# A change to a kernel

A Trainium2 kernel in Tile. Each change is traced through the code before it is run; then its result is given, and at the end why.

## The inputs

From the reference program:

~~~python
D_MODEL = 1024
BATCH = 1
SEQ = 2048
DEPTH = 1
GLA_HEADS = 4
GLA_WIDTH = 512
GLA_DV = GLA_WIDTH // GLA_HEADS
GLA_DK = GLA_DV // 2
GLA_KEY = GLA_HEADS * GLA_DK
GATE_RANK = 16
GATE_NORMALIZER = 16.0
GLA_CHUNK = 64
SG_GROUPS = 4
SG_WIDTH = 512
SG_CH = SG_WIDTH // SG_GROUPS
SG_CHUNK = 128
MIX_WIDTH = GLA_WIDTH + SG_WIDTH
D_FF = -(-8 * D_MODEL // (3 * 256)) * 256
NORM_EPS = 1e-5
W_Q = GLA_KEY
W_K = GLA_KEY
W_V = GLA_WIDTH
W_GLR = GATE_RANK
W_GOUT = GLA_WIDTH
W_SU = SG_WIDTH
W_SV = SG_WIDTH
IN_COLS = W_Q + W_K + W_V + W_GLR + W_GOUT + W_SU + W_SV
SPLITS = (W_Q,
          W_Q + W_K,
          W_Q + W_K + W_V,
          W_Q + W_K + W_V + W_GLR,
          W_Q + W_K + W_V + W_GLR + W_GOUT,
          W_Q + W_K + W_V + W_GLR + W_GOUT + W_SU)
kernel_name = "gla_sgu_parallel_hybrid_block"
_first_inputs = setup_inputs
_narrow_inputs = setup_inputs
~~~

The reference program's inputs, by name, type and shape:

~~~text
x: float32 [1, 2048, 1024]
norm1_w: float32 [1, 1024]
w_in: float32 [1, 1024, 2576]
w_gate_up: float32 [1, 16, 256]
b_gate_up: float32 [1, 256]
gla_norm_w: float32 [1, 128]
sg_ln_w: float32 [1, 4, 128]
sg_ln_b: float32 [1, 4, 128]
sg_w_s: float32 [1, 4, 128, 128]
sg_b_s: float32 [1, 4, 128]
w_out: float32 [1, 1024, 1024]
norm2_w: float32 [1, 1024]
w_ffn_gate: float32 [1, 1024, 2816]
w_ffn_up: float32 [1, 1024, 2816]
w_ffn_down: float32 [1, 2816, 1024]
final_norm_w: float32 [1024]
~~~

## The kernel

This version passes the check below. Parts that the changes do not touch are left out, as marked.

~~~python
from contextlib import ExitStack
import concourse.bass as bass
import concourse.tile as tile
from concourse import mybir
from concourse.masks import make_identity
from concourse._compat import with_exitstack
F32 = mybir.dt.float32
F32R = mybir.dt.float32r
I32 = mybir.dt.int32
BF16 = mybir.dt.bfloat16
AF = mybir.ActivationFunctionType
ALU = mybir.AluOpType
P = 128
D = 1024
T = 2048
NB = 512
TT = NB // P
KD = D // P
HEADS = 4
DK = 64
DV = 128
RANK = 16
CH = 64
DFF = 2816
NF = DFF // P
EPS = 1e-5
C_V, C_GLR, C_GOUT, C_SU, C_SV = 512, 1024, 1040, 1552, 2064
@with_exitstack
def hybrid_block(ctx, tc, x, norm1_w, w_in, w_gate_up, b_gate_up, gla_norm_w, sg_ln_w, sg_ln_b,
                 sg_w_s, sg_b_s, w_out, norm2_w, w_ffn_gate, w_ffn_up, w_ffn_down, final_norm_w, out):
    nc = tc.nc
    x2, o2 = x[0], out[0]
    w_in, w_out, w_g, w_u, w_d = w_in[0], w_out[0], w_ffn_gate[0], w_ffn_up[0], w_ffn_down[0]
    const = ctx.enter_context(tc.tile_pool(name="const", bufs=1))
    big = ctx.enter_context(tc.tile_pool(name="big", bufs=16))
    rawp = ctx.enter_context(tc.tile_pool(name="rawp", bufs=3))
    wp = ctx.enter_context(tc.tile_pool(name="wp", bufs=8))
    nwp = ctx.enter_context(tc.tile_pool(name="nwp", bufs=2))
    tp = ctx.enter_context(tc.tile_pool(name="tp", bufs=7))
    sm = ctx.enter_context(tc.tile_pool(name="sm", bufs=4))
    psp = ctx.enter_context(tc.tile_pool(name="psp", bufs=8, space=bass.MemoryType.PSUM))
    dram = ctx.enter_context(tc.tile_pool(name="dram", bufs=1, space=bass.MemoryType.DRAM))
    def ps():
        return psp.tile([P, 512], F32, name="ps", tag="ps")
    def bigt(dt, name):
        return big.tile([P, 4, 512], dt, name=name, tag="big")
    def tpt(name, dt=F32):
        return tp.tile([P, 512], dt, name=name, tag="tp")
    def f32(ap):
        return ap.bitcast(F32)
    bg = []
    def tick():
        for g in list(bg):
            if next(g, bg) is bg:
                bg.remove(g)
    def finish(g):
        while g in bg:
            if next(g, bg) is bg:
                bg.remove(g)
    def start(g):
        bg.append(g)
        return g
    half = const.tile([P, 4], F32, name="half")
    nc.vector.memset(half, -0.5)
    ident = const.tile([P, P], F32, name="ident")
    make_identity(nc, ident)
    def norm_w(w):
        t = nwp.tile([P, D], F32, name="nw", tag="nw")
        nc.sync.dma_start(t, w.partition_broadcast(P))
        return t
    def split(hi, lo, src):
        nc.scalar.copy(hi, src)
        nc.vector.tensor_tensor(lo, src, f32(hi), ALU.subtract)
    def view(pool, dt, name, a, b):
        t = pool.tile([P, 1024], dt, name=name, tag="slot")
        return t[:, :a * b].rearrange("p (a b) -> p a b", b=b)
    def load_w(srcs, a, b):
        raw = view(rawp, F32, "raw", a, b)
        o = 0
        for s in srcs:
            nc.sync.dma_start(raw[:, :, o:o + s.shape[2]], s)
            o += s.shape[2]
        hi, lo = view(wp, F32R, "whi", a, b), view(wp, F32R, "wlo", a, b)
        split(hi, lo, raw)
        return hi, lo
    def mm3(o, l, r, first, last):
        (lh, ll), (rh, rl) = l, r
        nc.tensor.matmul(o, lhsT=ll, rhs=rh, start=first, stop=False)
        nc.tensor.matmul(o, lhsT=lh, rhs=rl, start=False, stop=False)
        nc.tensor.matmul(o, lhsT=lh, rhs=rh, start=False, stop=last)
    def rsq(dst, ss, n, k):
        nc.vector.tensor_scalar(dst, ss, 1.0 / n, EPS, ALU.mult, ALU.add)
        nc.gpsimd.tensor_tensor(dst, dst, half[:, :k], ALU.pow)
    def row_rstd(src):
        junk = tp.tile([P, D], BF16, name="junk", tag="tp")
        st = sm.tile([P, 2], F32, name="st")
        nc.scalar.activation(junk, src, AF.Square, accum_out=st[:, 0:1])
        rsq(st[:, 1:2], st[:, 0:1], D, 1)
        return st[:, 1:2]
    class Act:
        def __init__(self, nk, name):
            self.nk = nk
            n = (nk + 3) // 4
            self.hi = [bigt(F32R, f"{name}h{i}") for i in range(n)]
            self.lo = [bigt(F32R, f"{name}l{i}") for i in range(n)]
        def __call__(self, k, a=0, b=NB):
            return self.hi[k // 4][:, k % 4, a:b], self.lo[k // 4][:, k % 4, a:b]
        def row(self, k, n=1):
            s = slice(k % 4, k % 4 + n)
            return self.hi[k // 4][:, s, :], self.lo[k // 4][:, s, :]
        def put(self, i, t, src):
            s = slice(t * P, (t + 1) * P)
            split(self.hi[i][:, :, s], self.lo[i][:, :, s], src.rearrange("p (a b) -> p a b", b=P))
    def row_tiles(u):
        return [u[t // 2].rearrange("p a b -> p (a b)")[:, (t % 2) * D:(t % 2 + 1) * D] for t in range(TT)]
    def norm_prep(src, w, xs=None):
        if xs is None:
            xs = rawp.tile([P, D], F32, name="xs", tag="slot")
        nc.vector.scalar_tensor_tensor(xs, src, row_rstd(src), w, ALU.mult, ALU.mult)
        return xs
    def norm_put(put, t, xs):
        for i in range(2):
            pt = ps()
            for k in range(4):
                nc.tensor.transpose(pt[:, k * P:(k + 1) * P], xs[:, (4 * i + k) * P:(4 * i + k + 1) * P], ident)
            put(i, t, pt)
    def dma_x(src, blk, ts=range(TT), hx=None):
        hx = hx or row_tiles([bigt(F32, f"hx{i}") for i in range(2)])
        for t in ts:
            r = blk * NB + t * P
            nc.sync.dma_start(hx[t], src[r:r + P, :])
        return hx
    def norm_rows(hx, put, w, xs=None):
        u = bigt(F32, "xsu").rearrange("p (c a) b -> p c (a b)", c=2)
        if xs is None:
            yield
            xs = norm_prep(hx[0], w, u[:, 0])
        for t in range(TT):
            nxt = norm_prep(hx[t + 1], w, u[:, (t + 1) % 2]) if t + 1 < TT else None
            yield
            norm_put(put, t, xs)
            xs = nxt
    def tok_load(w, col_list, k0, kk):
        return load_w([w[k0 * P:(k0 + kk) * P, c0:c0 + c].rearrange("(k p) c -> p k c", p=P) for c0, c in col_list], kk,
                      sum(c for _, c in col_list))
    def tok_group(w, col_list, act, ks=2, order=None, outer=False, done=None, before=None, ws=None, hook=None, pre=None):
        n = sum(c for _, c in col_list)
        order = order or list(range(0, act.nk, ks))
        acc = [None] * TT
        def load(k0):
            return tok_load(w, col_list, k0, min(ks, act.nk - k0))
        def products(t, k0, hi, lo):
            if acc[t] is None:
                acc[t] = ps()
            for j in range(hi.shape[1]):
                mm3(acc[t][:, :n], act(k0 + j, t * P, (t + 1) * P), (hi[:, j, :], lo[:, j, :]),
                    k0 == order[0] and j == 0, k0 == order[-1] and j == hi.shape[1] - 1)
        if outer:
            ws = ws or [load(k0) for k0 in order]
            for t in range(TT):
                for k0, (hi, lo) in zip(order, ws):
                    if hook:
                        hook(t, k0)
                    products(t, k0, hi, lo)
                done(t, acc[t])
                tick()
        else:
            for k0 in order:
                if before and k0 in before:
                    finish(before[k0])
                hi, lo = pre.pop(k0) if pre and k0 in pre else load(k0)
                for t in range(TT):
                    products(t, k0, hi, lo)
                    if k0 == order[-1]:
                        done(t, acc[t])
                tick()
    def col_load(w, c0):
        return [load_w([w[k0 * P:(k0 + 4) * P, c0:c0 + 2 * P].rearrange("(k p) c -> p k c", p=P)], 4, 2 * P) for k0 in (0, 4)]
    def col_pair(ws, act, a=0, b=NB):
        acc = [ps(), ps()]
        for i, (hi, lo) in enumerate(ws):
            for k in range(4):
                for c in range(2):
                    cs = slice(c * P, (c + 1) * P)
                    mm3(acc[c][:, :b - a], (hi[:, k, cs], lo[:, k, cs]), act(4 * i + k, a, b), i + k == 0, i == 1 and k == 3)
            tick()
        return acc
    hx = dma_x(x2, 0, [0])
    n1w = norm_w(norm1_w[0])
    xs0 = norm_prep(hx[0], n1w)
    first_cols = [(C_SV, 256), (C_GLR, RANK)]
    first_w = [tok_load(w_in, first_cols, k0, min(3, KD - k0)) for k0 in range(0, KD, 3)]
    dma_x(x2, 0, range(1, TT), hx)
    nT = Act(KD, "nT")
    g_n1 = norm_rows(hx, nT.put, n1w, xs0)
    next(g_n1)
    next(g_n1)
    start(g_n1)
    gnw = const.tile([P, DV], F32, name="gnw")
    nc.sync.dma_start(gnw, gla_norm_w[0].partition_broadcast(P))
    carry = const.tile([P, NB // CH, CH], F32, name="carry")
    nc.vector.memset(carry, 1.0)
    nc.vector.memset(carry[:, :, 0:1], 0.0)
    ones = tpt("ones")[:, :P]
    nc.vector.memset(ones, 1.0)
    keep = const.tile([P, P], F32, name="keep")
    nc.gpsimd.affine_select(keep, ones, [[1, P]], ALU.is_ge, 0.0, base=0, channel_multiplier=-1)
    nc.vector.memset(keep[0:CH, CH:P], 0.0)
    keep_i = keep.bitcast(I32)
    hd = dram.tile([T, D], F32, name="hd")
    ad = [dram.tile([7, NF // 2, P, NB], F32, name=f"ad{i}") for i in range(2)]
    td = dram.tile([4, NF // 2, P, 512], F32, name="td")
    bd = dram.tile([2, P, 4, NB], F32, name="bd")
    LR = 96
    wup = const.tile([LR, 2 * P], F32R, name="wup")
    glr = const.tile([P, TT, LR], F32, name="glr")
    nc.gpsimd.memset(glr, 0.0)
    wsT = const.tile([P, 4, P], F32, name="wsT")
    sgb = const.tile([P, 4, P], F32, name="sgb")
    cols = const.tile([P, 6], F32, name="cols")
    bgc, lnwc = cols[:, 0:2], cols[:, 2:6]
    def constants():
        wraw = tpt("wupraw")
        nc.gpsimd.memset(wraw[:LR, :2 * P], 0.0)
        for r in range(3):
            nc.sync.dma_start(wraw[32 * r:32 * r + RANK, :2 * P], w_gate_up[0])
        nc.scalar.copy(wup, wraw[:LR, :2 * P])
        nc.vector.tensor_tensor(wup[64:LR], wraw[64:LR, :2 * P], f32(wup[64:LR]), ALU.subtract)
        vecs = tpt("vecs")[:6, :P]
        nc.sync.dma_start(vecs[0:2], b_gate_up.rearrange("o (t p) -> (o t) p", p=P))
        nc.sync.dma_start(vecs[2:6], sg_ln_w[0])
        lnb_bc = tp.tile([P, 4, P], F32, name="lnb_bc", tag="tp")
        bs_bc = tp.tile([1, 4, P], F32, name="bs_bc", tag="tp")
        nc.sync.dma_start(lnb_bc, sg_ln_b[0].partition_broadcast(P))
        nc.sync.dma_start(bs_bc, sg_b_s[0].unsqueeze(0))
        raws = []
        for i in range(2):
            wraw = tpt("wraw").rearrange("p (a b) -> p a b", b=P)
            for j in range(2):
                nc.sync.dma_start(wraw[:, 2 * j], sg_w_s[0, 2 * i + j])
                nc.gpsimd.affine_select(wraw[:, 2 * j + 1], wraw[:, 2 * j], [[-1, P]], ALU.is_ge, 0.0, base=0, channel_multiplier=1)
                raws.append(wraw[:, 2 * j + 1])
        yield
        pv = ps()
        nc.tensor.transpose(pv[:, :6], vecs, ident[:6, :6])
        nc.vector.tensor_copy(cols, pv[:, :6])
        pw = ps()
        for g in range(4):
            nc.tensor.transpose(pw[:, g * P:(g + 1) * P], raws[g], ident)
        nc.vector.tensor_copy(wsT, pw.rearrange("p (a b) -> p a b", b=P))
        yield
        pb = ps()
        for g in range(4):
            o = pb[:, g * P:(g + 1) * P]
            nc.tensor.matmul(o, lhsT=lnb_bc[:, g, :], rhs=wsT[:, g, :], start=True, stop=False)
            nc.tensor.matmul(o, lhsT=ones[0:1, :], rhs=bs_bc[:, g, :], start=False, stop=True)
        nc.vector.tensor_copy(sgb, pb.rearrange("p (a b) -> p a b", b=P))
    def down_sums():
        for j in range(NF // 2):
            raw, t = bigt(F32, "wdraw"), bigt(F32, "wdt")
            for c in range(2):
                nc.sync.dma_start(raw[:, 2 * c:2 * c + 2].rearrange("p l d -> p (l d)"), w_d[(2 * j + c) * P:(2 * j + c + 1) * P, :])
            b11, b12, b21, b22 = (raw[:, i] for i in range(4))
            nc.vector.tensor_tensor(t[:, 0], b12, b11, ALU.subtract)
            nc.vector.tensor_tensor(t[:, 1], b22, t[:, 0], ALU.subtract)
            nc.vector.tensor_tensor(t[:, 2], b22, b12, ALU.subtract)
            nc.vector.tensor_tensor(t[:, 3], b21, t[:, 1], ALU.subtract)
            nc.sync.dma_start(td[:, j].rearrange("m p d -> p m d"), t)
            for _ in range(4):
                yield
    start(constants())
    start(down_sums())
    def mix(blk, nT, first_w, s0, s1):
        sv = bigt(F32, "sv")
        glrT = tp.tile([LR, NB], F32R, name="glrT", tag="tp")
        def first_done(t, acc):
            g = glr[:, t]
            hi = sm.tile([P, RANK], F32R, name="glrhi")
            nc.scalar.copy(hi, acc[:, 256:256 + RANK])
            nc.vector.tensor_copy(g[:, 0:RANK], f32(hi))
            nc.vector.tensor_copy(g[:, 64:64 + RANK], f32(hi))
            nc.vector.tensor_tensor(g[:, 32:32 + RANK], acc[:, 256:256 + RANK], f32(hi), ALU.subtract)
            nc.scalar.activation(sv[:, t, 0:256], acc[:, 0:256], AF.Gelu)
            start(glr_put(t, g))
        def glr_put(t, g):
            yield
            pg = ps()
            nc.tensor.transpose(pg[:LR, :P], g, ident)
            nc.vector.tensor_copy(glrT[:, t * P:(t + 1) * P], pg[:LR, :P])
        tok_group(w_in, first_cols, nT, ks=3, outer=blk == 0, done=first_done, ws=first_w)
        eu = bigt(F32, "eu")
        eu2 = bigt(F32, "eu2")
        eb, ei, ee = eu[:, 0:2], eu[:, 2:4], eu2[:, 0:2]
        kend = eu2[:, 2:4].rearrange("p a (c b) -> p (a c) b", b=2 * P).rearrange("p t (a b) -> p t a b", b=P)
        dec = sm.tile([P, 2, NB // CH], F32, name="dec", bufs=2)
        def decay():
            yield
            pks = [ps(), ps()]
            for p in range(2):
                nc.tensor.matmul(pks[p], lhsT=wup[:, p * P:(p + 1) * P], rhs=glrT, start=True, stop=True)
            for p in range(2):
                pk = pks[p]
# ... lines 303 to 307 left out
                nc.scalar.activation(ab, ab, AF.Ln, bias=1.0)
                nc.vector.tensor_tensor(la, la, ab, ALU.subtract)
                nc.vector.tensor_tensor_scan(bc, carry.rearrange("p c t -> p (c t)"), la, 0.0, ALU.mult, ALU.add)
                bc3 = bc.rearrange("p (c t) -> p c t", t=CH)
                nc.vector.tensor_tensor(la.rearrange("p (c t) -> p c t", t=CH), bc3[:, :, CH - 1:CH].to_broadcast([P, NB // CH, CH]), bc3, ALU.subtract)
                nc.scalar.activation(eb[:, p, :], bc, AF.Exp, scale=1.0 / 16.0)
                nc.scalar.activation(ei[:, p, :], bc, AF.Exp, scale=-1.0 / 16.0)
                nc.scalar.activation(ee[:, p, :], la, AF.Exp, scale=1.0 / 16.0)
                nc.vector.tensor_copy(dec[:, p, :], eb[:, p, :].rearrange("p (c t) -> p c t", t=CH)[:, :, CH - 1])
        g_dec = start(decay())
        ak = col_pair(col_load(w_in, 256), nT)
        finish(g_dec)
        for p in range(2):
            nc.vector.tensor_tensor(ei[:, p, :], ak[p], ei[:, p, :], ALU.mult)
            nc.vector.tensor_tensor(ee[:, p, :], ak[p], ee[:, p, :], ALU.mult)
        aq = col_pair(col_load(w_in, 0), nT)
        for p in range(2):
            nc.vector.scalar_tensor_tensor(eb[:, p, :], aq[p], DK ** -0.5, eb[:, p, :], ALU.mult, ALU.mult)
        qd, kinv = eb, ei
        v = bigt(F32, "v")
        def kend_put():
            yield
            for t in range(TT):
                pt = ps()
                for p in range(2):
                    nc.tensor.transpose(pt[:, p * P:(p + 1) * P], ee[:, p, t * P:(t + 1) * P], ident)
                nc.vector.tensor_copy(kend[:, t], pt[:, :2 * P].rearrange("p (a b) -> p a b", b=P))
                yield
        g_kend = start(kend_put())
        tok_group(w_in, [(C_V, 512)], nT, done=lambda t, acc: nc.scalar.copy(v[:, t, :], acc))
        finish(g_kend)
        stu = bigt(F32, "stu").rearrange("p a (b c) -> p (a b) c", c=2 * DV)
        states = [s0] + [stu[:, i].rearrange("p (a b) -> p a b", b=DV) for i in range(2 * TT - 1)] + [s1]
        scu = bigt(F32, "scu")
        scs = [scu[:, t].rearrange("p (h a b) -> p h a b", a=2, b=P) for t in range(TT)]
        nc.gpsimd.memset(scu, 0.0)
        def chunks():
            for t in range(TT):
                pu = [ps(), ps()]
                for c in range(2):
                    rows = slice(c * CH, (c + 1) * CH)
                    for h in range(HEADS):
                        p, hh = h // 2, h % 2
                        nc.tensor.matmul(pu[c][hh * DK:(hh + 1) * DK, p * DV:(p + 1) * DV],
                                         lhsT=kend[rows, t, p, hh * DK:(hh + 1) * DK],
                                         rhs=v[rows, t, h * DV:(h + 1) * DV], start=True, stop=True)
                for c in range(2):
                    state, new = states[2 * t + c:2 * t + c + 2]
                    for p in range(2):
                        nc.vector.scalar_tensor_tensor(new[:, p, :], state[:, p, :], dec[:, p, 2 * t + c:2 * t + c + 1],
                                                       pu[c][:, p * DV:(p + 1) * DV], ALU.mult, ALU.add)
                pq = [ps(), ps()]
                for p in range(2):
                    for hh in range(2):
                        nc.tensor.matmul(pq[hh][:, p * P:(p + 1) * P],
                                         lhsT=kinv[hh * DK:(hh + 1) * DK, p, t * P:(t + 1) * P],
                                         rhs=qd[hh * DK:(hh + 1) * DK, p, t * P:(t + 1) * P], start=True, stop=True)
                for hh in range(2):
                    nc.vector.copy_predicated(scs[t][:, hh], keep_i.unsqueeze(1).to_broadcast([P, 2, P]),
                                              pq[hh][:, :2 * P].rearrange("p (a b) -> p a b", b=P))
                yield
        g_chunks = start(chunks())
        tok_group(w_in, [(C_SV + 256, 256)], nT, ks=4,
                  done=lambda t, acc: nc.scalar.activation(sv[:, t, 256:512], acc[:, :256], AF.Gelu))
        def sv_norm():
            for t in range(TT):
                st = sm.tile([P, 4, 6], F32, name="bst")
                mv = sm.tile([P, 4, 2], F32, name="mv")
                rs = sm.tile([P, 4], F32, name="rs")
# ... lines 377 to 380 left out
                for g in range(4):
                    sl = sv[:, t, g * P:(g + 1) * P]
                    nc.vector.tensor_scalar(sl, sl, mv[:, g, 0:1], rs[:, g:g + 1], ALU.subtract, ALU.mult)
                yield
        g_svn = start(sv_norm())
        gw = bigt(F32, "gw")
        def gate_done(t, acc):
            nc.scalar.activation(gw[:, t, :], acc, AF.Silu)
            g3 = gw[:, t, :].rearrange("p (h e) -> p h e", e=DV)
            nc.vector.tensor_tensor(g3, g3, gnw.unsqueeze(1).to_broadcast([P, HEADS, DV]), ALU.mult)
        tok_group(w_in, [(C_GOUT, 512)], nT, done=gate_done)
        finish(g_chunks)
        finish(g_svn)
        mixT = Act(KD, "mixT")
        def attend():
            oms = []
            for t in range(TT + 2):
                if t >= 2:
                    pt = ps()
                    for h in range(HEADS):
                        nc.tensor.transpose(pt[:, h * P:(h + 1) * P], oms[t - 2][:, h * DV:(h + 1) * DV], ident)
                    mixT.put(0, t - 2, pt)
                if t >= TT:
                    yield
                    continue
                ss = sm.tile([P, HEADS], F32, name="ss")
                om, sq = tpt("om"), tpt("sq")
                oms.append(om)
                pos = [ps(), ps()]
                for p in range(2):
                    o = [pos[hh][:, p * DV:(p + 1) * DV] for hh in range(2)]
                    for hh in range(2):
                        h = 2 * p + hh
                        nc.tensor.matmul(o[hh], lhsT=scs[t][:, hh, p, :], rhs=v[:, t, h * DV:(h + 1) * DV], start=True, stop=False)
                    for c in range(2):
                        for hh in range(2):
                            nc.tensor.matmul(o[hh][c * CH:(c + 1) * CH],
                                             lhsT=qd[hh * DK:(hh + 1) * DK, p, t * P + c * CH:t * P + (c + 1) * CH],
                                             rhs=states[2 * t + c][hh * DK:(hh + 1) * DK, p, :], start=False, stop=True)
                for h in range(HEADS):
                    p, hh = h // 2, h % 2
                    nc.scalar.activation(sq[:, :DV], pos[hh][:, p * DV:(p + 1) * DV], AF.Square, accum_out=ss[:, h:h + 1])
                rsq(ss, ss, DV, HEADS)
                for h in range(HEADS):
                    p, hh = h // 2, h % 2
                    nc.vector.scalar_tensor_tensor(om[:, h * DV:(h + 1) * DV], pos[hh][:, p * DV:(p + 1) * DV], ss[:, h:h + 1],
                                                   gw[:, t, h * DV:(h + 1) * DV], ALU.mult, ALU.mult)
                yield
        g_att = start(attend())
        def gate_pair(i, acc):
            sus = []
            for c in range(2):
# ... lines 433 to 451 left out
        return mixT, g_att, pre
    def residual(hx, dh, acc, t):
        sl = hx[t][:, dh * 512:(dh + 1) * 512]
        nc.vector.tensor_tensor(sl, acc, sl, ALU.add)
    def project(blk, hx, mixT, g_att, pre, put, outer, ahead=None):
        def norm2_put(t, xs):
            yield
            if t == TT - 1:
                yield
            norm_put(put, t, xs)
        def out_done(t, acc):
            residual(hx, 1, acc, t)
            r = blk * NB + t * P
            nc.sync.dma_start(hd[r:r + P, :], hx[t])
            if outer:
                gens.append(start(norm2_put(t, norm_prep(hx[t], n2w))))
        def hook(t, k0):
            if t == TT - 1 and k0 == 0:
                ahead(2)
            if t == TT - 1 and k0 == KD - 2:
                finish(gens[t - 1])
        gens = []
        n2w = norm_w(norm2_w[0])
        tok_group(w_out, [(0, 512)], mixT, order=[4, 6, 0, 2], before={0: g_att}, pre=pre, done=lambda t, acc: residual(hx, 0, acc, t))
        tok_group(w_out, [(512, 512)], mixT, outer=outer, done=out_done, hook=hook)
        if not outer:
            start(norm_rows(hx, put, n2w))
        return gens
    ORDER = (1, 2, 5, 7, 6, 3, 4)
    AHEAD = 6
    class Weights:
        def __init__(self, w, c0, act, put, tmp, unit=False):
            srcs = [w[k0 * P:(k0 + 4) * P, c0:c0 + 2 * P].rearrange("(k p) c -> p k c", p=P) for k0 in (0, 4)]
            if unit:
                u = bigt(F32, "raw2").rearrange("p a (b c) -> p (a b) c", c=2 * P)
                raws = [u[:, 0:4], u[:, 4:8]]
            else:
                raws = [view(rawp, F32, "raw", 4, 2 * P) for _ in range(2)]
            for r, x in zip(raws, srcs):
                nc.sync.dma_start(r, x)
            self.a = {(c, j): raws[j][:, :, c * P:(c + 1) * P] for c in range(2) for j in range(2)}
            self.act, self.put, self.tmp, self.op, self.t = act, put, tmp, {}, {}
        def prep(self, m):
            a = self.a
            def comb(x, y, op, dst=None):
                dst = tpt("sw").rearrange("p (a b) -> p a b", b=P) if dst is None else dst
                nc.vector.tensor_tensor(dst, x, y, op)
                return dst
# ... lines 500 to 509 left out
            o = wp.tile([P, 2, 4, P], F32R, name="op", tag="slot")
            split(o[:, 0], o[:, 1], src)
            self.op[m] = o[:, 0], o[:, 1]
        def mul(self, m):
# ... lines 514 to 532 left out
            elif m == 4:
                nc.vector.tensor_tensor(t[7], t[7], o, ALU.add)
                self.put(1, 0, t[7], t[1], t[7])
    def gate_up(s, act):
        def matrices(i):
            unit = []
            def part(k):
                if not unit:
                    unit.append(bigt(F32, "cg"))
                return unit[0][:, k]
            def put_gate(c, l, x, y, tmp):
                g = part(2 * c + l)
                nc.vector.tensor_tensor(g, x, y, ALU.add)
                nc.scalar.activation(g, g, AF.Silu)
            def put_up(c, l, x, y, tmp):
                g = part(2 * c + l)
                u = tpt("u") if tmp is None else tmp
                nc.vector.tensor_tensor(u, x, y, ALU.add)
                nc.vector.tensor_tensor(g, u, g, ALU.mult)
                at = {(0, 0): 1, (1, 0): 2, (1, 1): 4}
                if (c, l) in at:
                    nc.sync.dma_start(ad[s][at[c, l] - 1, i], g)
                if (c, l) == (1, 0):
                    cs = bigt(F32, "cs")
                    a11, a21, a12, a22 = (part(k) for k in range(4))
                    nc.vector.tensor_tensor(cs[:, 0], a21, a22, ALU.add)
                    nc.vector.tensor_tensor(cs[:, 1], cs[:, 0], a11, ALU.subtract)
                    nc.vector.tensor_tensor(cs[:, 2], a11, a21, ALU.subtract)
                    nc.vector.tensor_tensor(cs[:, 3], a12, cs[:, 1], ALU.subtract)
                    nc.sync.dma_start(ad[s][4:7, i].rearrange("m p t -> p m t"), cs[:, 0:3])
                    nc.sync.dma_start(ad[s][2, i], cs[:, 3])
            def tmp_gate(m):
                return tpt("p1") if m == 1 else part({5: 1, 7: 2, 0: 3}[m])
            def tmp_up(m):
                return tpt(f"p{m}")
            return [lambda: Weights(w_g, 2 * i * P, act, put_gate, tmp_gate),
                    lambda: Weights(w_u, 2 * i * P, act, put_up, tmp_up, i == 0)]
        seq = []
        for i in range(NF // 2):
            mats = matrices(i)
            if i == 0:
                seq += [(2 * i + j, mats[j], m) for m in ORDER for j in range(2)]
            else:
                seq += [(2 * i + j, mats[j], m) for j in range(2) for m in ORDER]
        made, preps = {}, iter(seq)
        todo = [0]
        def ahead(n):
            while todo[0] < min(n, len(seq)):
                key, make, m = next(preps)
                if key not in made:
                    made[key] = make()
                made[key].prep(m)
                todo[0] += 1
        def run(late):
            for at, (key, _, m) in enumerate(seq):
                ahead(at + AHEAD + 1)
                if at == len(seq) - 5:
                    start(late)
                made[key].mul(m)
                tick()
        return ahead, run
    def down(s):
        wd = w_d.rearrange("(j c p) (l d) -> c l p j d", c=2, p=P, d=512)
        right = {1: wd[0, 0], 2: wd[1, 0], 3: wd[1, 1]}
        right.update({m: td[i].rearrange("j p d -> p j d") for i, m in enumerate((5, 6, 7, 4))})
        order = (1, 2, 6, 5, 7, 3, 4)
        grans = [(m, j, min(2, NF // 2 - j)) for m in order for j in range(0, NF // 2, 2)]
        loaded = []
        hx = []
        def unit_parts(name, k):
            a = bigt(F32R, name).rearrange("p (x a) b -> p x a b", x=2)
            return a[:, 0, :k], a[:, 1, :k]
        def load(spare=False):
            m, j, k = grans.pop(0)
            raw = view(rawp, F32, "raw", k, NB)
            nc.sync.dma_start(raw, ad[s][m - 1, j:j + k].rearrange("j p t -> p j t"))
            a = unit_parts("aop", k)
            split(*a, raw)
            if spare:
                raw = view(rawp, F32, "raw", k, NB)
                nc.sync.dma_start(raw, right[m][:, j:j + k])
                b = unit_parts("bop", k)
                split(*b, raw)
            else:
                b = load_w([right[m][:, j:j + k]], k, 512)
            loaded.append((a, b))
        def begin():
            load()
            yield
            load()
        def load_h():
            for i in range(2):
                us = [bigt(F32, f"hx{k}") for k in range(2)]
                hx.extend(row_tiles(us))
            for i in range(2):
                for t in range(TT):
                    dma_x(hd, 2 * s + i, [t], hx[i * TT:(i + 1) * TT])
                    yield
        def run(nxt):
# ... lines 632 to 634 left out
            def drain(m, t, o):
                h = {(i, l): hx[i * TT + t][:, l * 512:(l + 1) * 512] for i in range(2) for l in range(2)}
                ut = u[:, t]
                def add(i, l, y):
                    nc.vector.tensor_tensor(h[i, l], h[i, l], y, ALU.add)
                def finish_row(i, first):
                    st = sm.tile([P, 4], F32, name="st2")
                    for l in (first, 1 - first):
                        junk = tpt("junk", BF16)
                        nc.scalar.activation(junk, h[i, l], AF.Square, accum_out=st[:, l:l + 1])
                    nc.vector.tensor_tensor(st[:, 2:3], st[:, 0:1], st[:, 1:2], ALU.add)
                    rsq(st[:, 3:4], st[:, 2:3], D, 1)
                    r = (2 * s + i) * NB + t * P
                    for l in range(2):
                        cs = slice(l * 512, (l + 1) * 512)
                        nc.vector.scalar_tensor_tensor(h[i, l], h[i, l], st[:, 3:4], fw[:, cs], ALU.mult, ALU.mult)
                        nc.sync.dma_start(o2[r:r + P, cs], h[i, l])
                if m == 1:
                    nc.scalar.copy(ut, o)
                    add(0, 0, ut)
                elif m == 2:
                    add(0, 0, o)
                elif m == 6:
                    nc.vector.tensor_tensor(ut, ut, o, ALU.add)
                elif m == 5:
                    x = tpt("x")
                    nc.vector.tensor_tensor(x, ut, o, ALU.add)
                    add(0, 1, x)
                    add(1, 1, x)
                elif m == 7:
                    add(1, 1, o)
                    nc.vector.tensor_tensor(ut, ut, o, ALU.add)
                    add(1, 0, ut)
                elif m == 3:
                    add(0, 1, o)
                    finish_row(0, 0)
                elif m == 4:
                    add(1, 0, o)
                    finish_row(1, 1)
            def products(o, t, j, a, b, k):
                ts = slice(t * P, (t + 1) * P)
                mm3(o, (a[0][:, k, ts], a[1][:, k, ts]), (b[0][:, k], b[1][:, k]), j + k == 0, j + k == NF // 2 - 1)
            steps = range(0, NF // 2, 2)
            for m in order:
                if m == order[-1] and nxt is None:
                    while grans:
                        load(len(loaded) >= 4)
                    for t in range(TT):
                        o = ps()
                        for j, (a, b) in zip(steps, loaded):
                            for k in range(a[0].shape[1]):
                                products(o, t, j, a, b, k)
                        drain(m, t, o)
                    break
                acc = [ps() for _ in range(TT)]
                for j in steps:
                    while len(loaded) < 3 and grans:
                        load()
                    a, b = loaded.pop(0)
                    for k in range(a[0].shape[1]):
                        for t in range(TT):
                            products(acc[t], t, j, a, b, k)
                    tick()
                if m == order[-2] and nxt:
                    nxt()
                for t in range(TT):
                    drain(m, t, acc[t])
        return begin, run
    cs = [const.tile([P, 2, DV], F32, name=f"cs{i}") for i in range(2)]
    nc.vector.memset(cs[0], 0.0)
    for s in range(2):
        blk = 2 * s
        mixT, g_att, pre = mix(blk, nT, first_w, cs[0], cs[1])
        first_w = None
        hx1 = dma_x(x2, blk + 1)
        nT = Act(KD, "nT")
        g_n1 = start(norm_rows(hx1, nT.put, norm_w(norm1_w[0])))
        b1 = [None, None]
        def put_first(i, t, pt):
            if b1[i] is None:
                b1[i] = bigt(F32, f"b1{i}")
            nc.scalar.copy(b1[i][:, :, t * P:(t + 1) * P], pt.rearrange("p (a b) -> p a b", b=P))
            if t == TT - 1:
                nc.sync.dma_start(bd[i], b1[i])
        project(blk, hx, mixT, g_att, pre, put_first, False)
        finish(g_n1)
        blk += 1
        mixT, g_att, pre = mix(blk, nT, None, cs[1], cs[0])
        hx = hx1
        b1 = [bigt(F32, f"b1{i}") for i in range(2)]
        b2 = [None, None]
        tm = {}
        def operand(m, src):
            tm[m] = bigt(F32R, f"t{m}h"), bigt(F32R, f"t{m}l")
            split(*tm[m], src)
        def put_second(i, t, pt):
            ts = slice(t * P, (t + 1) * P)
            if b2[i] is None:
                b2[i] = bigt(F32, f"b2{i}")
            nc.scalar.copy(b2[i][:, :, ts], pt.rearrange("p (a b) -> p a b", b=P))
            if i == 0:
                if 5 not in tm:
                    tm[5] = bigt(F32R, "t5h"), bigt(F32R, "t5l")
                d = tpt("t5").rearrange("p (a b) -> p a b", b=P)
                nc.vector.tensor_tensor(d, b2[0][:, :, ts], b1[0][:, :, ts], ALU.subtract)
                split(tm[5][0][:, :, ts], tm[5][1][:, :, ts], d)
            else:
                b12, b22, b11, b21 = (b[:, :, ts] for b in b2 + b1)
                nc.vector.tensor_tensor(b12, b22, b12, ALU.subtract)
                nc.vector.tensor_tensor(b11, b12, b11, ALU.add)
                nc.vector.tensor_tensor(b21, b21, b11, ALU.subtract)
        def first_operands():
            for i in range(2):
                nc.sync.dma_start(b1[i], bd[i])
            yield
            operand(1, b1[0])
            yield
            operand(2, b1[1])
        start(first_operands())
        ahead, run = gate_up(s, tm)
        gens = project(blk, hx, mixT, g_att, pre, put_second, True, ahead)
        def last_operands():
            for g in gens:
                while g in bg:
                    yield
            for m, b in ((7, b2[0]), (6, b1[0]), (3, b2[1]), (4, b1[1])):
                operand(m, b)
                yield
        start(last_operands())
        d_start, d_run = down(s)
        run(d_start())
        tm.clear()
        nxt = {}
        def prefetch():
            nxt["hx"] = dma_x(x2, 2 * s + 2)
            nxt["nT"] = Act(KD, "nT")
            nxt["g"] = start(norm_rows(nxt["hx"], nxt["nT"].put, norm_w(norm1_w[0])))
        d_run(prefetch if s == 0 else None)
        if s == 0:
            finish(nxt["g"])
            hx, nT = nxt["hx"], nxt["nT"]
_INS = ['x', 'norm1_w', 'w_in', 'w_gate_up', 'b_gate_up', 'gla_norm_w', 'sg_ln_w', 'sg_ln_b', 'sg_w_s', 'sg_b_s',
        'w_out', 'norm2_w', 'w_ffn_gate', 'w_ffn_up', 'w_ffn_down', 'final_norm_w']
_OUTS = [((1, 2048, 1024), 'float32')]
def kernel(**inputs):
# ... lines 780 to 785 left out
    arrays, args = {}, []
    for name in _INS:
        a = _np.ascontiguousarray(inputs[name])
        arrays[f"in_{name}_dram"] = a
        args.append(nc.dram_tensor(f"in_{name}_dram", a.shape, _mybir.dt.from_np(a.dtype), kind="ExternalInput").ap())
    for i, (shape, dtype) in enumerate(_OUTS):
        dt = _mybir.dt.from_np(_np.dtype(dtype))
        args.append(nc.dram_tensor(f"out_{i}_dram", shape, dt, kind="ExternalOutput").ap())
# ... lines 794 to 799 left out
~~~

## The check

Each version is built for the chip and then run in the instruction-level simulator with its race detector on. The run must end, and the outputs must be finite and agree with the reference within bounds. A version can fail by a data race, a semaphore race, a deadlock, NaN or inf, wrong values, a read of memory that it has not written, or a refusal by the build. The simulator fills memory that was never written with NaN and refuses most reads of bytes that still belong to an earlier tile. Tile gives a tile its slot at its first write; tiles of one tag take their slots in the order in which the code first writes them, while other ready work may be reordered; a deadlock over slots is found when the kernel is built.

## Change 1, to the kernel above

~~~diff
--- before.py
+++ after.py
@@ -130,11 +130,11 @@
             r = blk * NB + t * P
             nc.sync.dma_start(hx[t], src[r:r + P, :])
         return hx
-    def norm_rows(hx, put, w, xs=None):
+    def norm_rows(hx, put, w, first=False):
         u = bigt(F32, "xsu").rearrange("p (c a) b -> p c (a b)", c=2)
-        if xs is None:
-            yield
-            xs = norm_prep(hx[0], w, u[:, 0])
+        if not first:
+            yield
+        xs = norm_prep(hx[0], w, u[:, 0])
         for t in range(TT):
             nxt = norm_prep(hx[t + 1], w, u[:, (t + 1) % 2]) if t + 1 < TT else None
             yield
@@ -143,7 +143,7 @@
     def tok_load(w, col_list, k0, kk):
         return load_w([w[k0 * P:(k0 + kk) * P, c0:c0 + c].rearrange("(k p) c -> p k c", p=P) for c0, c in col_list], kk,
                       sum(c for _, c in col_list))
-    def tok_group(w, col_list, act, ks=2, order=None, outer=False, done=None, before=None, ws=None, hook=None, pre=None):
+    def tok_group(w, col_list, act, ks=2, order=None, outer=None, done=None, before=None, ws=None, hook=None, pre=None):
         n = sum(c for _, c in col_list)
         order = order or list(range(0, act.nk, ks))
         acc = [None] * TT
@@ -157,12 +157,14 @@
                     k0 == order[0] and j == 0, k0 == order[-1] and j == hi.shape[1] - 1)
         if outer:
             ws = ws or [load(k0) for k0 in order]
-            for t in range(TT):
+            for ts in outer:
                 for k0, (hi, lo) in zip(order, ws):
                     if hook:
-                        hook(t, k0)
-                    products(t, k0, hi, lo)
-                done(t, acc[t])
+                        hook(ts[-1], k0)
+                    for t in ts:
+                        products(t, k0, hi, lo)
+                for t in ts:
+                    done(t, acc[t])
                 tick()
         else:
             for k0 in order:
@@ -187,14 +189,14 @@
         return acc
     hx = dma_x(x2, 0, [0])
     n1w = norm_w(norm1_w[0])
-    xs0 = norm_prep(hx[0], n1w)
+    dma_x(x2, 0, [1], hx)
     first_cols = [(C_SV, 256), (C_GLR, RANK)]
-    first_w = [tok_load(w_in, first_cols, k0, min(3, KD - k0)) for k0 in range(0, KD, 3)]
-    dma_x(x2, 0, range(1, TT), hx)
     nT = Act(KD, "nT")
-    g_n1 = norm_rows(hx, nT.put, n1w, xs0)
+    g_n1 = norm_rows(hx, nT.put, n1w, True)
     next(g_n1)
     next(g_n1)
+    first_w = [tok_load(w_in, first_cols, k0, min(3, KD - k0)) for k0 in range(0, KD, 3)]
+    dma_x(x2, 0, range(2, TT), hx)
     start(g_n1)
     gnw = const.tile([P, DV], F32, name="gnw")
     nc.sync.dma_start(gnw, gla_norm_w[0].partition_broadcast(P))
@@ -203,9 +205,10 @@
     nc.vector.memset(carry[:, :, 0:1], 0.0)
     ones = tpt("ones")[:, :P]
     nc.vector.memset(ones, 1.0)
-    keep = const.tile([P, P], F32, name="keep")
-    nc.gpsimd.affine_select(keep, ones, [[1, P]], ALU.is_ge, 0.0, base=0, channel_multiplier=-1)
-    nc.vector.memset(keep[0:CH, CH:P], 0.0)
+    keep = const.tile([P, CH], F32, name="keep")
+    for c in range(2):
+        rows = slice(c * CH, (c + 1) * CH)
+        nc.gpsimd.affine_select(keep[rows], ones[rows, :CH], [[1, CH]], ALU.is_ge, 0.0, base=0, channel_multiplier=-1)
     keep_i = keep.bitcast(I32)
     hd = dram.tile([T, D], F32, name="hd")
     ad = [dram.tile([7, NF // 2, P, NB], F32, name=f"ad{i}") for i in range(2)]
@@ -256,6 +259,8 @@
             nc.tensor.matmul(o, lhsT=ones[0:1, :], rhs=bs_bc[:, g, :], start=False, stop=True)
         nc.vector.tensor_copy(sgb, pb.rearrange("p (a b) -> p a b", b=P))
     def down_sums():
+        for _ in range(8):
+            yield
         for j in range(NF // 2):
             raw, t = bigt(F32, "wdraw"), bigt(F32, "wdt")
             for c in range(2):
@@ -270,7 +275,7 @@
                 yield
     start(constants())
     start(down_sums())
-    def mix(blk, nT, first_w, s0, s1):
+    def mix(blk, nT, first_w):
         sv = bigt(F32, "sv")
         glrT = tp.tile([LR, NB], F32R, name="glrT", tag="tp")
         def first_done(t, acc):
@@ -287,7 +292,7 @@
             pg = ps()
             nc.tensor.transpose(pg[:LR, :P], g, ident)
             nc.vector.tensor_copy(glrT[:, t * P:(t + 1) * P], pg[:LR, :P])
-        tok_group(w_in, first_cols, nT, ks=3, outer=blk == 0, done=first_done, ws=first_w)
+        tok_group(w_in, first_cols, nT, ks=3, outer=((0,), (1,), (2,), (3,)) if blk == 0 else None, done=first_done, ws=first_w)
         eu = bigt(F32, "eu")
         eu2 = bigt(F32, "eu2")
         eb, ei, ee = eu[:, 0:2], eu[:, 2:4], eu2[:, 0:2]
@@ -320,10 +325,22 @@
         for p in range(2):
             nc.vector.tensor_tensor(ei[:, p, :], ak[p], ei[:, p, :], ALU.mult)
             nc.vector.tensor_tensor(ee[:, p, :], ak[p], ee[:, p, :], ALU.mult)
+        left = bigt(F32, "left").rearrange("p (a b) c -> p a b c", b=2)
+        rights = [bigt(F32, f"right{i}").rearrange("p t (a b d) -> p t b a d", b=2, d=DV) for i in range(2)]
+        def right(n):
+            return rights[n % 2][:, n // 2]
+        def mine(hh):
+            return slice(hh * DK, (hh + 1) * DK)
+        def other(hh):
+            return mine(1 - hh)
+        for hh in range(2):
+            nc.gpsimd.memset(left[other(hh), hh], 0.0)
         aq = col_pair(col_load(w_in, 0), nT)
         for p in range(2):
-            nc.vector.scalar_tensor_tensor(eb[:, p, :], aq[p], DK ** -0.5, eb[:, p, :], ALU.mult, ALU.mult)
-        qd, kinv = eb, ei
+            for hh in range(2):
+                rows = mine(hh)
+                nc.vector.scalar_tensor_tensor(left[rows, hh, p], aq[p][rows], DK ** -0.5, eb[rows, p, :], ALU.mult, ALU.mult)
+        kinv = ei
         v = bigt(F32, "v")
         def kend_put():
             yield
@@ -335,12 +352,11 @@
                 yield
         g_kend = start(kend_put())
         tok_group(w_in, [(C_V, 512)], nT, done=lambda t, acc: nc.scalar.copy(v[:, t, :], acc))
+        for c in range(2):
+            for hh in range(2):
+                src = v[c * CH:(c + 1) * CH].rearrange("q t (a b d) -> q (t a) b d", b=2, d=DV)[:, :, hh]
+                nc.sync.dma_start(rights[c][other(hh)].rearrange("q t b a d -> q (t a) b d")[:, :, hh], src)
         finish(g_kend)
-        stu = bigt(F32, "stu").rearrange("p a (b c) -> p (a b) c", c=2 * DV)
-        states = [s0] + [stu[:, i].rearrange("p (a b) -> p a b", b=DV) for i in range(2 * TT - 1)] + [s1]
-        scu = bigt(F32, "scu")
-        scs = [scu[:, t].rearrange("p (h a b) -> p h a b", a=2, b=P) for t in range(TT)]
-        nc.gpsimd.memset(scu, 0.0)
         def chunks():
             for t in range(TT):
                 pu = [ps(), ps()]
@@ -352,20 +368,28 @@
                                          lhsT=kend[rows, t, p, hh * DK:(hh + 1) * DK],
                                          rhs=v[rows, t, h * DV:(h + 1) * DV], start=True, stop=True)
                 for c in range(2):
-                    state, new = states[2 * t + c:2 * t + c + 2]
+                    n = 2 * t + c
                     for p in range(2):
-                        nc.vector.scalar_tensor_tensor(new[:, p, :], state[:, p, :], dec[:, p, 2 * t + c:2 * t + c + 1],
-                                                       pu[c][:, p * DV:(p + 1) * DV], ALU.mult, ALU.add)
+                        for hh in range(2):
+                            rows = mine(hh)
+                            new = right(n + 1)[rows, hh, p] if n + 1 < NB // CH else state[rows, p]
+                            nc.vector.scalar_tensor_tensor(new, right(n)[rows, hh, p], dec[rows, p, n:n + 1],
+                                                           pu[c][rows, p * DV:(p + 1) * DV], ALU.mult, ALU.add)
                 pq = [ps(), ps()]
                 for p in range(2):
-                    for hh in range(2):
-                        nc.tensor.matmul(pq[hh][:, p * P:(p + 1) * P],
-                                         lhsT=kinv[hh * DK:(hh + 1) * DK, p, t * P:(t + 1) * P],
-                                         rhs=qd[hh * DK:(hh + 1) * DK, p, t * P:(t + 1) * P], start=True, stop=True)
+                    for c in range(2):
+                        ts = slice((2 * t + c) * CH, (2 * t + c + 1) * CH)
+                        for hh in range(2):
+                            nc.tensor.matmul(pq[hh][other(hh), (2 * p + c) * CH:(2 * p + c + 1) * CH],
+                                             lhsT=kinv[mine(hh), p, ts], rhs=left[mine(hh), hh, p, ts], start=True, stop=True)
                 for hh in range(2):
-                    nc.vector.copy_predicated(scs[t][:, hh], keep_i.unsqueeze(1).to_broadcast([P, 2, P]),
-                                              pq[hh][:, :2 * P].rearrange("p (a b) -> p a b", b=P))
+                    rows = other(hh)
+                    nc.vector.copy_predicated(left[rows, hh, :, t * P:(t + 1) * P].rearrange("q p (c i) -> q p c i", i=CH),
+                                              keep_i[rows].unsqueeze(1).unsqueeze(1).to_broadcast([CH, 2, 2, CH]),
+                                              pq[hh][rows, :4 * CH].rearrange("q (p c i) -> q p c i", c=2, i=CH))
                 yield
+        for hh in range(2):
+            nc.scalar.copy(right(0)[mine(hh), hh], state[mine(hh)])
         g_chunks = start(chunks())
         tok_group(w_in, [(C_SV + 256, 256)], nT, ks=4,
                   done=lambda t, acc: nc.scalar.activation(sv[:, t, 256:512], acc[:, :256], AF.Gelu))
@@ -408,15 +432,11 @@
                 oms.append(om)
                 pos = [ps(), ps()]
                 for p in range(2):
-                    o = [pos[hh][:, p * DV:(p + 1) * DV] for hh in range(2)]
                     for hh in range(2):
-                        h = 2 * p + hh
-                        nc.tensor.matmul(o[hh], lhsT=scs[t][:, hh, p, :], rhs=v[:, t, h * DV:(h + 1) * DV], start=True, stop=False)
-                    for c in range(2):
-                        for hh in range(2):
-                            nc.tensor.matmul(o[hh][c * CH:(c + 1) * CH],
-                                             lhsT=qd[hh * DK:(hh + 1) * DK, p, t * P + c * CH:t * P + (c + 1) * CH],
-                                             rhs=states[2 * t + c][hh * DK:(hh + 1) * DK, p, :], start=False, stop=True)
+                        for c in range(2):
+                            n = 2 * t + c
+                            nc.tensor.matmul(pos[hh][c * CH:(c + 1) * CH, p * DV:(p + 1) * DV],
+                                             lhsT=left[:, hh, p, n * CH:(n + 1) * CH], rhs=right(n)[:, hh, p], start=True, stop=True)
                 for h in range(HEADS):
                     p, hh = h // 2, h % 2
                     nc.scalar.activation(sq[:, :DV], pos[hh][:, p * DV:(p + 1) * DV], AF.Square, accum_out=ss[:, h:h + 1])
@@ -677,34 +697,38 @@
             steps = range(0, NF // 2, 2)
             for m in order:
                 if m == order[-1] and nxt is None:
-                    while grans:
-                        load(len(loaded) >= 4)
-                    for t in range(TT):
-                        o = ps()
+                    for ts in ((0, 1), (2,), (3,)):
+                        acc = {t: ps() for t in ts}
                         for j, (a, b) in zip(steps, loaded):
                             for k in range(a[0].shape[1]):
-                                products(o, t, j, a, b, k)
-                        drain(m, t, o)
+                                for t in ts:
+                                    products(acc[t], t, j, a, b, k)
+                        for t in ts:
+                            drain(m, t, acc[t])
                     break
                 acc = [ps() for _ in range(TT)]
                 for j in steps:
-                    while len(loaded) < 3 and grans:
-                        load()
+                    while len(loaded) < (5 if m == order[-2] and nxt is None else 3) and grans:
+                        load(len(loaded) >= 3)
                     a, b = loaded.pop(0)
                     for k in range(a[0].shape[1]):
                         for t in range(TT):
                             products(acc[t], t, j, a, b, k)
                     tick()
-                if m == order[-2] and nxt:
-                    nxt()
+                if m == order[-2]:
+                    if nxt:
+                        nxt()
+                    else:
+                        while grans:
+                            load(len(loaded) >= 4)
                 for t in range(TT):
                     drain(m, t, acc[t])
         return begin, run
-    cs = [const.tile([P, 2, DV], F32, name=f"cs{i}") for i in range(2)]
-    nc.vector.memset(cs[0], 0.0)
+    state = const.tile([P, 2, DV], F32, name="state")
+    nc.vector.memset(state, 0.0)
     for s in range(2):
         blk = 2 * s
-        mixT, g_att, pre = mix(blk, nT, first_w, cs[0], cs[1])
+        mixT, g_att, pre = mix(blk, nT, first_w)
         first_w = None
         hx1 = dma_x(x2, blk + 1)
         nT = Act(KD, "nT")
@@ -716,17 +740,18 @@
             nc.scalar.copy(b1[i][:, :, t * P:(t + 1) * P], pt.rearrange("p (a b) -> p a b", b=P))
             if t == TT - 1:
                 nc.sync.dma_start(bd[i], b1[i])
-        project(blk, hx, mixT, g_att, pre, put_first, False)
+        project(blk, hx, mixT, g_att, pre, put_first, None)
         finish(g_n1)
         blk += 1
-        mixT, g_att, pre = mix(blk, nT, None, cs[1], cs[0])
+        mixT, g_att, pre = mix(blk, nT, None)
         hx = hx1
         b1 = [bigt(F32, f"b1{i}") for i in range(2)]
         b2 = [None, None]
         tm = {}
         def operand(m, src):
             tm[m] = bigt(F32R, f"t{m}h"), bigt(F32R, f"t{m}l")
-            split(*tm[m], src)
+            for k in range(4):
+                split(tm[m][0][:, k], tm[m][1][:, k], src[:, k])
         def put_second(i, t, pt):
             ts = slice(t * P, (t + 1) * P)
             if b2[i] is None:
@@ -738,26 +763,29 @@
                 d = tpt("t5").rearrange("p (a b) -> p a b", b=P)
                 nc.vector.tensor_tensor(d, b2[0][:, :, ts], b1[0][:, :, ts], ALU.subtract)
                 split(tm[5][0][:, :, ts], tm[5][1][:, :, ts], d)
-            else:
-                b12, b22, b11, b21 = (b[:, :, ts] for b in b2 + b1)
-                nc.vector.tensor_tensor(b12, b22, b12, ALU.subtract)
-                nc.vector.tensor_tensor(b11, b12, b11, ALU.add)
-                nc.vector.tensor_tensor(b21, b21, b11, ALU.subtract)
+        def sums():
+            b12, b22, b11, b21 = b2 + b1
+            return (b12, b22, b12, ALU.subtract), (b11, b12, b11, ALU.add), (b21, b21, b11, ALU.subtract)
         def first_operands():
             for i in range(2):
                 nc.sync.dma_start(b1[i], bd[i])
             yield
+            yield
             operand(1, b1[0])
             yield
             operand(2, b1[1])
         start(first_operands())
         ahead, run = gate_up(s, tm)
-        gens = project(blk, hx, mixT, g_att, pre, put_second, True, ahead)
+        gens = project(blk, hx, mixT, g_att, pre, put_second, ((0, 1), (2,), (3,)), ahead)
         def last_operands():
             for g in gens:
                 while g in bg:
                     yield
-            for m, b in ((7, b2[0]), (6, b1[0]), (3, b2[1]), (4, b1[1])):
+            s7, s6, s4 = sums()
+            for m, b, args in ((7, b2[0], s7), (6, b1[0], s6), (3, b2[1], None), (4, b1[1], s4)):
+                if args:
+                    for k in range(4):
+                        nc.vector.tensor_tensor(*(b[:, k] for b in args[:3]), args[3])
                 operand(m, b)
                 yield
         start(last_operands())
~~~

### Trace

1. Hunks in order.
- `norm_rows`: `xs0` in `rawp` is dropped; tile 0 goes into `u[:, 0]` (tag `big`).
- `tok_group`: `outer` becomes groups of tiles; up to two `ps` accumulators are open.
- Prologue: `first_w` and the loads of `hx[2]`, `hx[3]` move behind two `next(g_n1)`.
- `keep` becomes [128, 64], two `affine_select` on partitions 0-63 and 64-127.
- `down_sums` starts 8 ticks later.
- `mix`: `left`, `right0`, `right1` replace `stu`, `scu` (tag `big`); four SBUF-to-SBUF DMAs of `v`; new state chain; `pq` writes `other(hh)`; `attend` has one matmul per chunk.
- `down`: deeper prefetch when `nxt is None`.
- `state` replaces `cs`; `operand` splits per row; `sums` move into `last_operands`.

2. Does the prologue read `hx` before its load? The first `next` runs `norm_prep(hx[0])` and `norm_prep(hx[1])`; both rows are loaded above. The second `next` runs `norm_put` for t=0, then the loop top for t=1: `nxt = norm_prep(hx[t + 1], w, u[:, (t + 1) % 2])`, which reads `hx[2]`, and only then yields. `dma_x(x2, 0, range(2, TT), hx)` now stands after both `next` calls. In the passing version `dma_x(x2, 0, range(1, TT), hx)` preceded both.

3. What does `hx[2]` hold at that point? `row_tiles` gives `u[t // 2]`, so rows 0 and 1 lie in `hx0` and rows 2 and 3 in `hx1`. `dma_x(x2, 0, [0])` creates both tiles and writes row 0; `dma_x(x2, 0, [1], hx)` writes row 1. `hx1` has no write traced. `row_rstd(src)` issues `nc.scalar.activation(junk, src, AF.Square, ...)` on it, and the `scalar_tensor_tensor` reads it again. Dependencies follow trace order, so these reads have no writer to wait for; the later DMA into `hx[2]` is seen as a write after a read. The tile's first access is a read, while a slot is given at the first write. This holds on every schedule: an unwritten read of `hx1`, bytes 0-4095 per partition.

4. The yield count is checked against the consumer, in case step 2 miscounts. `tok_group` in block 0 runs products for t=0 before any tick, and ticks after each group. `norm_put` for t=0 must therefore be traced by the second `next`, and t=1 at the first tick. With `first=True` there is no leading yield, so the first `next` stops at the yield of t=0 and the second at the yield of t=1. The prep of `hx[2]` precedes that yield. The count agrees with the old code, and step 2 stands. `hx[3]` is read at the first tick, after its DMA. `u[:, 0]` is rewritten for t=2 after the transposes of t=0, which Tile orders.

5. `keep`. With the channel counted from the operand's start, both halves give i − q ≥ 0, a causal 64×64 mask with keys on partitions. If the channel were absolute, rows 64-127 would be all zero and heads with hh=0 would lose the scores inside a chunk. The Trainium skill does not say which; the worst case is wrong values, later than step 3.

6. `left` is [P, hh, p, 512]. The memset covers `left[other(hh), hh]`, q fills `left[mine(hh), hh, p]`, so all bytes are written. The q product takes `aq[p][rows]` from PSUM and `eb[rows, p, :]` from SBUF on the same partitions. `copy_predicated` writes `left[other(hh), hh]`, with mask, data and output all starting on `other(hh)`; masked places keep the zero.

7. `rights[c]` is [P, t, hh, p, 128] with memory order t, p, hh, d. The DMA rearrangement `(t a)` merges strides 512 and 256 with a=2, which is uniform. Source `v[c*CH:(c+1)*CH]` at head 2a+hh lands on `other(hh)` of `rights[c]`, chunk n=2t+c, matching `right(n)`. The mine rows: n=0 from `nc.scalar.copy(right(0)[mine(hh), hh], state[mine(hh)])`, n=1..7 from the chain, and n=7 writes `state[rows, p]`. The next block copies it in. `state` is defined before the first call of `mix`.

8. PSUM. `pq[hh]` has row tile `mine(hh)`, so each row tile keeps its own tile and bank. Outputs take columns (2p+c)·64, up to 256. `attend` contracts over 128 rows: q·state on the mine half, scores·v on the other half. Each is `start=True, stop=True`. The Trainium skill, PSUM — Partial Sum Buffer, states that a first matmul clears written-bits and not data, so the p=0 columns survive the p=1 matmuls.

9. `project`. The hook gets `ts[-1]`; for group (3,), `gens[2]` exists since groups (0,1) and (2,) have appended three generators. `ahead(2)` needs `tm[1]` only in `mul`, which is left out. There are now 3 ticks instead of 4. `first_operands` needs 4 ticks and also gets the 4 ticks of the first `tok_group`, so it ends before `last_operands` overwrites `b1`. `tm[5]` reads `b2[0]` and `b1[0]` inside `gens`, before s7 and s6. The order s7, operand 7, s6, operand 6, operand 3, s4 reproduces the old sums, and `b22` is never overwritten.

10. `down`, last block. During m=3, `loaded` fills to 5 and pops to 4. After its six steps four grants of m=4 are loaded; `while grans` adds the other two as spare, giving six for `zip(steps, loaded)`. `wp` holds two slots for each non-spare load; load with `len(loaded) >= 3` is spare at lengths 3 and 4, so from the second step on every new load is spare. All six grants of m=4 then take `aop` and `bop`: 12 `big` slots. `hx` holds 4 more, and `u` is used by `drain`, but its allocation is left out. The first four m=4 grants are loaded at j=4, 6, 8, 10 of m=3, all spare. So 12 + 4 = 16 slots before `u`. If `u` is a `big` tile, its last use is the drain of m=7, so it is released before. While the last two loads are made, the m=3 units are released as their matmuls end, which need no further slot. The total is exactly 16 of 16 and can close; a slot deadlock is possible only through lines that are left out.

11. `mix` slots: three tiles replace two and are first written earlier. In block 1: `hx`-tiles 2, `nT` 4, `sv`, `eu`, `eu2`, `left`, `v`, two rights, `gw`, then `mixT` 4 after `eu`, `eu2` are released, plus 2 or 3 from `down_sums`. That is near 16, but the `down_sums` tiles drain without waiting on `mix`. `gate_pair` is left out, so the sum cannot be finished.

12. Weighing. Step 3 is certain and sits in the prologue, ahead of everything else: `norm_prep(hx[2])` is traced before the DMA that first writes `hx1`. A slot deadlock (steps 10, 11) would be found at build, but it is only possible. The builder might refuse a read of a tile with no write, or NaN might pass through to the output; neither is shown by the printed lines. The mask of step 5 comes later. The forecast is failure by a read of memory never written.

Verdict before the run: it reads memory that it has not written, or goes out of bounds (chance of passing: 4 in 100).

### Result

The version read memory that it had not written, or went out of bounds.

~~~text
RuntimeError: Attempt to read data for sbuf tensor hx1_89 (id: 9) accessed memory that's uninitialized
~~~

## Trying a fix

Steps 2 and 3 found this fault: the uninitialized `hx1` (printed as `hx1_89`, id 9) holds `hx[2]`, read by the second `next(g_n1)`. The load of rows 2 and 3 must precede that call; placed between the two calls, it keeps the weights behind the first preparations.

~~~diff
--- before.py
+++ after.py
@@ -195,7 +195,7 @@
     g_n1 = norm_rows(hx, nT.put, n1w, True)
     next(g_n1)
+    dma_x(x2, 0, range(2, TT), hx)
     next(g_n1)
     first_w = [tok_load(w_in, first_cols, k0, min(3, KD - k0)) for k0 in range(0, KD, 3)]
-    dma_x(x2, 0, range(2, TT), hx)
     start(g_n1)
     gnw = const.tile([P, DV], F32, name="gnw")
~~~

Rows 2 and 3 are now written before `norm_prep(hx[2])` is traced, so its reads have a DMA to wait for. The patch adds no tile. A later fault may have been hidden: the new `left` and `rights` paths, or the `big` slots in the last `down`, where 12 operand tiles and 4 `hx` tiles fill all 16. The chain and the printed releases look consistent, so a pass is likely. Chance of passing: 85 in 100.

The patched version passed the check.

The run confirms that loading rows 2 and 3 between the two calls closes the fault, and that the new attention operands and the tight slots of the last `down` pass this check; the patched version was not run on a chip. The patch cures the fault. Only the load of `hx[2]` had to precede the second call; `hx[3]` is first read at the first tick, as step 4 counts. The patch gives up one part of the change: these two row loads are again traced ahead of the second call, and now ahead of the loads in `first_w`.

## Why change 1 failed

The deciding rule comes from the trace order and the message: a read must be traced after the write that fills its bytes. Before the change, `dma_x(x2, 0, range(1, TT), hx)` stood above both `next` calls.

A chip would be harmed too (not run): the load of `hx[2]` is ordered after the read, so 128 token rows of block 0 would be normalised from stale SBUF bytes.

The trace in hindsight. Steps 2 and 3 decided it, and both hold.

Steps 9, 10 and 11 rested partly on left-out lines (`mul`, `u`, `gate_pair`). The failing run shows that the build neither refused the unwritten read nor found a slot deadlock, and the patched version passed with those hunks in place. It also keeps the `keep` lines of step 5, which settles that doubt for the simulator only.

To carry over. When a load is moved below calls that may read its rows, such as hand-driven `next()` calls of a generator that prepares tile t+1 before each yield, count which rows each call reads and confirm that their DMAs are traced earlier.
